# Down projection: the low part of odd w_down chunks is made by negation and an accumulating DMA instead of a Vector subtraction

A Trainium2 kernel in raw Bass, reviewed for correctness before it was run.

## The reference

~~~python
import jax, jax.numpy as jnp
from jax import lax
import numpy as np
D_MODEL = 2048
BATCH = 1
SEQ = 256
DEPTH = 1
MLSTM_HEADS = 8
MLSTM_QK_DIM = D_MODEL // 16
MLSTM_V_DIM = D_MODEL // 8
MLSTM_QK_WIDTH = MLSTM_HEADS * MLSTM_QK_DIM
MLSTM_WIDTH = MLSTM_HEADS * MLSTM_V_DIM
CHUNK = 128
CONV_WIDTH = D_MODEL
CONV_K = 3
D_FF = ((8 * D_MODEL // 3 + 255) // 256) * 256
EPS = 1e-6
IN_SIZES = (MLSTM_QK_WIDTH, MLSTM_QK_WIDTH, MLSTM_WIDTH, MLSTM_WIDTH,
            MLSTM_HEADS, MLSTM_HEADS,
            CONV_WIDTH, CONV_WIDTH, CONV_WIDTH,
            D_MODEL, D_MODEL)
IN_WIDTH = sum(IN_SIZES)
kernel_name = "hybrid_mlstm_shortconv_gated_block"
def rmsnorm(x, g):
    xf = x.astype(jnp.float32)
    r = lax.rsqrt(jnp.mean(xf * xf, axis=-1, keepdims=True) + EPS)
    return (xf * r * g.astype(jnp.float32)).astype(x.dtype)
def split_columns(p):
    idx = []
    acc = 0
    for s in IN_SIZES[:-1]:
        acc += s
        idx.append(acc)
    return jnp.split(p, idx, axis=-1)
def mlstm_chunkwise(q, k, v, i_pre, f_pre):
    bsz, s_len, h, dk = q.shape
    dv = v.shape[-1]
    nc = s_len // CHUNK
    f32 = jnp.float32
    def to_chunks(t):
        return t.astype(f32).reshape(bsz, nc, CHUNK, h, -1).transpose(1, 0, 3, 2, 4)
    def gate_chunks(t):
        return t.astype(f32).reshape(bsz, nc, CHUNK, h).transpose(1, 0, 3, 2)
    log_f = jax.nn.log_sigmoid(f_pre.astype(f32))
    xs = (to_chunks(q), to_chunks(k), to_chunks(v), gate_chunks(i_pre), gate_chunks(log_f))
    causal = jnp.tril(jnp.ones((CHUNK, CHUNK), dtype=bool))
    def step(carry, inp):
        c_state, n_state, m_state = carry
        qc, kc, vc, li, lf = inp
        b = jnp.cumsum(lf, axis=-1)
        g = b[..., -1]
        dmat = b[..., :, None] - b[..., None, :] + li[..., None, :]
        dmat = jnp.where(causal, dmat, -jnp.inf)
        m_inter = b + m_state[..., None]
        m_comb = jnp.maximum(m_inter, jnp.max(dmat, axis=-1))
        w = jnp.exp(dmat - m_comb[..., None])
        scores = jnp.einsum('bhtk,bhsk->bhts', qc, kc) * w
        inter = jnp.exp(m_inter - m_comb)
        num = (jnp.einsum('bhts,bhsv->bhtv', scores, vc)
               + inter[..., None] * jnp.einsum('bhtk,bhkv->bhtv', qc, c_state))
        den = jnp.sum(scores, axis=-1) + inter * jnp.einsum('bhtk,bhk->bht', qc, n_state)
        h_out = num / jnp.maximum(jnp.abs(den), jnp.exp(-m_comb))[..., None]
        a = g[..., None] - b + li
        m_new = jnp.maximum(g + m_state, jnp.max(a, axis=-1))
        decay = jnp.exp(g + m_state - m_new)
        wk = jnp.exp(a - m_new[..., None])
        c_new = decay[..., None, None] * c_state + jnp.einsum('bhs,bhsk,bhsv->bhkv', wk, kc, vc)
        n_new = decay[..., None] * n_state + jnp.einsum('bhs,bhsk->bhk', wk, kc)
        return (c_new, n_new, m_new), h_out
    init = (jnp.zeros((bsz, h, dk, dv), f32), jnp.zeros((bsz, h, dk), f32), jnp.zeros((bsz, h), f32))
    _, hs = lax.scan(step, init, xs)
    return hs.transpose(1, 0, 3, 2, 4).reshape(bsz, s_len, h, dv)
def causal_depthwise_conv(u, w):
    s_len = u.shape[1]
    up = jnp.pad(u, ((0, 0), (CONV_K - 1, 0), (0, 0)))
    y = w[0] * up[:, 0:s_len]
    for j in range(1, CONV_K):
        y = y + w[j] * up[:, j:j + s_len]
    return y
def setup_inputs(seed: int = 0) -> dict:
    key = jax.random.key(seed)
    ks = jax.random.split(key, 16)
    f32 = jnp.float32
    nrm = lambda k, shape, scale: (jax.random.normal(k, shape, f32) * scale).astype(f32)
    x = jax.random.normal(ks[0], (BATCH, SEQ, D_MODEL), f32)
    norm_mix = 1.0 + nrm(ks[1], (DEPTH, D_MODEL), 0.02)
    w_in = nrm(ks[2], (DEPTH, D_MODEL, IN_WIDTH), D_MODEL ** -0.5)
    b_igate = nrm(ks[3], (DEPTH, MLSTM_HEADS), 0.1)
    b_fgate = (jnp.linspace(3.0, 6.0, MLSTM_HEADS, dtype=f32)[None, :]
               + nrm(ks[4], (DEPTH, MLSTM_HEADS), 0.1))
    conv_w = nrm(ks[5], (DEPTH, CONV_K, CONV_WIDTH), CONV_K ** -0.5)
    mh_norm = 1.0 + nrm(ks[6], (DEPTH, MLSTM_WIDTH), 0.02)
    w_branch_a = nrm(ks[7], (DEPTH, MLSTM_WIDTH, D_MODEL), MLSTM_WIDTH ** -0.5)
    w_branch_b = nrm(ks[8], (DEPTH, CONV_WIDTH, D_MODEL), CONV_WIDTH ** -0.5)
    w_out = nrm(ks[9], (DEPTH, D_MODEL, D_MODEL), D_MODEL ** -0.5)
    norm_ffn = 1.0 + nrm(ks[10], (DEPTH, D_MODEL), 0.02)
    w_gate = nrm(ks[11], (DEPTH, D_MODEL, D_FF), D_MODEL ** -0.5)
    w_up = nrm(ks[12], (DEPTH, D_MODEL, D_FF), D_MODEL ** -0.5)
    w_down = nrm(ks[13], (DEPTH, D_FF, D_MODEL), D_FF ** -0.5)
    norm_final = 1.0 + nrm(ks[14], (D_MODEL,), 0.02)
    return {"x": x, "norm_mix": norm_mix, "w_in": w_in, "b_igate": b_igate, "b_fgate": b_fgate,
            "conv_w": conv_w, "mh_norm": mh_norm, "w_branch_a": w_branch_a,
            "w_branch_b": w_branch_b, "w_out": w_out, "norm_ffn": norm_ffn,
            "w_gate": w_gate, "w_up": w_up, "w_down": w_down, "norm_final": norm_final}
def reference(x, norm_mix, w_in, b_igate, b_fgate, conv_w, mh_norm, w_branch_a,
              w_branch_b, w_out, norm_ffn, w_gate, w_up, w_down, norm_final):
    bsz, s_len, _ = x.shape
    for l in range(DEPTH):
        h = rmsnorm(x, norm_mix[l])
        proj = jnp.einsum('bsd,de->bse', h, w_in[l])
        q, k, v, o_pre, i_pre, f_pre, cb, cc, cx, ga, gb = split_columns(proj)
        q = q.reshape(bsz, s_len, MLSTM_HEADS, MLSTM_QK_DIM) * (MLSTM_QK_DIM ** -0.5)
        k = k.reshape(bsz, s_len, MLSTM_HEADS, MLSTM_QK_DIM)
        v = v.reshape(bsz, s_len, MLSTM_HEADS, MLSTM_V_DIM)
        hm = mlstm_chunkwise(q, k, v, i_pre + b_igate[l], f_pre + b_fgate[l])
        hm = hm * lax.rsqrt(jnp.mean(hm * hm, axis=-1, keepdims=True) + EPS)
        hm = hm.reshape(bsz, s_len, MLSTM_WIDTH) * mh_norm[l].astype(jnp.float32)
        hm = (jax.nn.sigmoid(o_pre.astype(jnp.float32)) * hm).astype(x.dtype)
        y_a = jnp.einsum('bse,ed->bsd', hm, w_branch_a[l])
        u = causal_depthwise_conv(cc * cx, conv_w[l])
        y_b = jnp.einsum('bse,ed->bsd', cb * u, w_branch_b[l])
        merged = jax.nn.sigmoid(ga) * y_a + jax.nn.sigmoid(gb) * y_b
        x = x + jnp.einsum('bsd,de->bse', merged, w_out[l])
        hf = rmsnorm(x, norm_ffn[l])
        act = jax.nn.silu(jnp.einsum('bsd,df->bsf', hf, w_gate[l])) * jnp.einsum('bsd,df->bsf', hf, w_up[l])
        x = x + jnp.einsum('bsf,fd->bsd', act, w_down[l])
    return rmsnorm(x, norm_final)
_drawn_inputs = setup_inputs
def setup_inputs(seed=0):
    import zlib
    import numpy as np
    out = dict(_drawn_inputs(seed))
    spreads = {}
    factors = {'b_igate': 64.0, 'mh_norm': 8.0, 'norm_ffn': 4.4, 'norm_final': 7.775}
    for name, (base, spread) in spreads.items():
        noise = np.random.default_rng([zlib.crc32(name.encode()), seed]).standard_normal(out[name].shape)
        drawn = base * np.exp(spread * noise) if base else spread * noise
        out[name] = __import__('jax').numpy.asarray(drawn.astype(out[name].dtype))
    for name, factor in factors.items():
        out[name] = (out[name] * factor).astype(out[name].dtype)
    return out
~~~

## The kernel before

This version passed the check below.

Parts that the change does not touch are left out, as marked.

~~~python
from contextlib import ExitStack
import numpy as np
import concourse.bass as bass
from concourse import mybir
ALU = mybir.AluOpType
ACT = mybir.ActivationFunctionType
AX = mybir.AxisListType
F32 = mybir.dt.float32
F32R = mybir.dt.float32r
P = 128
COLS = 512
RAW_SLOTS = 4
SPLIT_SLOTS = 2
KB = 4
MASKED = -1e30
def starts(turn):
    return isinstance(turn, int) and turn == 0
class Chunk:
    def __init__(self, at, turn=0, stride=0):
        self.at, self.turn, self.stride = at, turn, stride
    def count(self, more):
        return self.at + more + self.turn * self.stride
    def landed(self):
        return 16 * (self.at // RAW_SLOTS + 1) + self.turn * (16 * self.stride // RAW_SLOTS)
    def next(self):
        return Chunk(self.at + 1, self.turn, self.stride)
    @property
    def raw(self):
        return self.at % RAW_SLOTS
    @property
    def split(self):
        return self.at % SPLIT_SLOTS
def hybrid_block(nc, x, norm_mix, w_in, b_igate, b_fgate, conv_w, mh_norm, w_branch_a, w_branch_b,
                 w_out, norm_ffn, w_gate, w_up, w_down, norm_final, out):
    _, SEQ, D = x.shape
    H = b_igate.shape[1]
    DK, DV = D // 16, D // 8
    CHUNK = 128
    RT = SEQ // P
    KC = D // P
    F = w_gate.shape[2]
    FC = F // P
    NB = D // COLS
    FB = F // COLS
    TAPS = conv_w.shape[1]
    EPS = 1e-6
    QK_SCALE = float(DK) ** -0.5
    assert RT == 2 and CHUNK == P and DK == P and KC == 16 and NB == 4 and TAPS == 3
    C_QK, C_V, C_O = 0, 2 * H * DK, 2 * H * DK + H * DV
    C_GATES = C_O + H * DV
    C_CB = C_GATES + 2 * H
    C_CC, C_CX = C_CB + D, C_CB + 2 * D
    C_GA, C_GB = C_CB + 3 * D, C_CB + 4 * D
    BC = KC // KB
    G_QK = 0
    G_V = G_QK + 4 * BC
    G_CONV = G_V + 4 * BC
    G_O = G_CONV + 3 * NB * BC
    G_MERGE = G_O + NB * BC
    G_OUT = G_MERGE + 4 * NB * BC
    G_FFN = G_OUT + NB * BC
    G_DOWN = G_FFN + 2 * FB * BC
    G_END = G_DOWN + FC
    A_V, A_CONV = 4, 8
    A_O = A_CONV + 2 * NB
    A_MERGE = A_O + NB
    A_FFN = A_MERGE + 2 * NB
    V_MERGE = NB
    V_OUT = V_MERGE + 2 * NB
    V_FFN = V_OUT + NB
# ... lines 71 to 76 left out
    with ExitStack() as ctx:
        BASE = -(-nc.sbuf_base // 64) * 64
        CH = KB * COLS * 4
        AT = KC * SEQ * 4
        RING = BASE
# ... lines 82 to 84 left out
        Z = R3 + 2 * AT
# ... lines 86 to 107 left out
        VX = RT * H * (DV + 1) * 4
# ... lines 109 to 115 left out
        PAD = 32 - (TAPS - 1)
# ... lines 117 to 122 left out
        hm = at("hm", [P, RT, COLS], F32, s + 4096)
        s += 8192
        row = lambda name, k, n=RT: at(name, [H, n, P], F32, s + 1024 * k)
        r_a, r_lf, r_t, r_b, r_M, r_bM, r_negM = (row(n, k) for k, n in enumerate(
            ["r_a", "r_lf", "r_t", "r_b", "r_M", "r_bM", "r_negM"]))
        r_emc, r_wk, r_int = row("r_emc", 7), row("r_wk", 8, 1), at("r_int", [H, 1, P], F32, s + 8704)
        neg = at("neg", [64, RT, P], F32R, s + 1024 * 2)
        sel = [at(f"sel{b}", [64, RT, P], F32R, s + 1024 * b) for b in range(2)]
        s += 9216
        inter = at("inter", [P, DV + 1], F32, s)
        num = at("num", [P, DV + 1], F32, s + 1056)
        mT_hi, mT_lo = at("mT_hi", [P, KC, SEQ], F32R, Z), at("mT_lo", [P, KC, SEQ], F32R, Z + AT)
        gate = at("gate", [P, RT, COLS], F32, Z + 2 * AT)
        prod = at("prod", [P, RT, COLS], F32, Z + 2 * AT + 4096)
        merged = at("merged", [P, RT, COLS], F32, Z + 2 * AT + 8192)
        g_final = at("g_final", [P, D], F32, Z)
        y = at("y", [P, RT, D], F32, Z + D * 4)
        sq_y = at("sq_y", [P, D], F32, Z + 3 * D * 4)
        CONST = Z + 2 * AT + 12288
        assert s + 2 * 1056 <= CONST, (s, CONST)
        s = CONST
        ident = at("ident", [P, P], F32, s)
        causal = at("causal", [P, P], F32, s + 512)
        vecT = at("vecT", [P, 96], F32, s + 1024)
        ones = at("ones", [64, P], F32R, s + 1408)
        cols = at("cols", [P, 6, H], F32, s + 1920)
        head_cols = at("head_cols", [P, 2, 6], F32, s + 2112)
        gate_bias = at("gate_bias", [H, 2], F32, s + 2176)
        half = at("half", [P, 2 * H], F32, s + 2208)
        ss = at("ss", [P, 2 * H], F32, s + 2272)
        rstd = at("rstd", [P, 2 * H], F32, s + 2336)
# ... lines 154 to 162 left out
        A_IN, WK, INT, EMC = 0, 2, 3, 4
        V_MIX, V_MH, V_FN, V_TAP = 0, KC, 2 * KC, 3 * KC
        ps = ctx.enter_context(nc.psum_tensor("ps", [P, 8, COLS], F32))
        def sem(name):
            return ctx.enter_context(nc.semaphore(name))
# ... lines 168 to 183 left out
        staged, turned, turned_out = sem("staged"), sem("turned"), sem("turned_out")
        selected, scored, weighed, exped, scores_done = (sem("selected"), sem("scored"), sem("weighed"),
                                                         sem("exped"), sem("scores_done"))
        kw_done, first_done, state_out, h0_done = sem("kw_done"), sem("first_done"), sem("state_out"), sem("h0_done")
        second_done, inter_out = sem("second_done"), sem("inter_out")
        h1_done, den_step = sem("h1_done"), sem("den_step")
        cb_turned, cb_out = sem("cb_turned"), sem("cb_out")
        p_turned, p_copied, p_read = sem("p_turned"), sem("p_copied"), sem("p_read")
        tap_step, u_done, cu_hi, cu_lo = sem("tap_step"), sem("u_done"), sem("cu_hi"), sem("cu_lo")
        h_squared, h_mean, h_rstd, hm_done = sem("h_squared"), sem("h_mean"), sem("h_rstd"), sem("hm_done")
        grp_turned, grp_hi, grp_lo = sem("grp_turned"), sem("grp_hi"), sem("grp_lo")
        m_done, x1_squared, x1_summed, x1_mean, x1_rstd = (sem("m_done"), sem("x1_squared"), sem("x1_summed"),
                                                           sem("x1_mean"), sem("x1_rstd"))
        act_turned, act_out_of = sem("act_turned"), sem("act_out_of")
        a_hi_staged, a_lo_staged = sem("a_hi_staged"), sem("a_lo_staged")
        down_done, y_sum, y_squared, y_total = sem("down_done"), sem("y_sum"), sem("y_squared"), sem("y_total")
        y_mean, y_rstd, y_gained = sem("y_mean"), sem("y_rstd"), sem("y_gained")
        y_left, y_right = sem("y_left"), sem("y_right")
        block = ctx.enter_context(nc.Block())
        GRP_HM, GRP_M, GRP_F = 0, NB, 2 * NB
        HI_HM, HI_M, HI_F = 0, NB * KB, NB * KB + NB
        @block.sync
        def _(sp):
            def load(chunk, source):
                if not (isinstance(chunk.turn, int) and chunk.count(0) < RAW_SLOTS):
                    sp.wait_ge(lo_split, chunk.count(1 - RAW_SLOTS))
                dst = w_raw[:, chunk.raw, :]
                if len(source.shape) == 3:
                    dst = dst.rearrange("p (k n) -> p k n", k=KB)
                sp.dma_start(dst, source).then_inc(raw_landed[chunk.raw], 16)
            def load_block(at_chunk, turn, stride, w, col):
                for q in range(BC):
                    load(Chunk(at_chunk + q, turn, stride), w[:, q * KB:(q + 1) * KB, bass.ds(col, COLS)])
            kp = lambda v: v.rearrange("o (k p) -> (o k) p", p=P)
            def load_x(g):
                sp.dma_start(xn[:, :, g * COLS:(g + 1) * COLS],
# ... lines 220 to 254 left out
            load(Chunk(G_OUT + BC), w_out_k[:, 0:KB, COLS:2 * COLS])
            sp.wait_ge(lo_used, G_OUT)
            sp.dma_start(x1[:], x_rows).then_inc(x_again, 16)
            for q in range(1, BC):
# ... lines 259 to 264 left out
            load_ffn(0)
            sp.wait_ge(lo_used, G_FFN)
            sp.dma_start(g_final[:], norm_final.rearrange("(a n) -> a n", a=1).to_broadcast([P, D])).then_inc(
                final_landed, 16)
# ... lines 269 to 281 left out
        def _(pool):
            pool.memset(ident[:], 0.0).then_inc(setup, 1)
            pool.memset(causal[:], 0.0).then_inc(setup, 1)
            pool.wait_ge(setup, 2)
            pool.affine_select(out=ident[:], in_=ident[:], compare_op=ALU.not_equal, fill=1.0, base=0,
                               pattern=[[-1, P]], channel_multiplier=1).then_inc(setup, 1)
            pool.memset(half[:], -0.5).then_inc(setup, 1)
            pool.memset(ones[:].bitcast(F32), 1.0).then_inc(setup2, 1)
            pool.affine_select(out=causal[:], in_=causal[:], compare_op=ALU.is_ge, fill=MASKED, base=0,
                               pattern=[[1, P]], channel_multiplier=-1).then_inc(setup2, 1)
            pool.memset(ones_p[:], 1.0).then_inc(setup2, 1)
            pool.memset(wg[:].bitcast(F32), 0.0).then_inc(setup2, 1)
            pool.memset(neg[:].bitcast(F32), 0.0).then_inc(setup2, 1)
            def rstd_of(mean, source, total, result, squared, width, done):
                nc.gpsimd.tensor_scalar(out=total, in0=source, scalar1=1.0 / width, scalar2=EPS,
                                        op0=ALU.mult, op1=ALU.add).then_inc(mean, 1)
                pool.wait_ge(mean, squared)
                nc.gpsimd.tensor_tensor(out=result, in0=total, in1=half[:, 0:result.shape[1]],
                                        op=ALU.pow).then_inc(done, 1)
            pool.wait_ge(setup, 4)
            for r in range(RT):
                pool.wait_ge(x_squared, r + 1)
                rstd_of(x_mean, ssx[:, 0, r:r + 1], ssx[:, 1, r:r + 1], r_x[:, 0, r:r + 1], r + 1, D, x_rstd)
            pool.wait_ge(x_lo_done, KC)
            pool.wait_ge(gw_lo, 1)
            pool.memset(vx[:, :, :, DV:DV + 1], 1.0).then_inc(setup2, 1)
            pool.memset(pT[:, :, PAD:PAD + TAPS - 1], 0.0).then_inc(setup2, 1)
            qk_heads = qk[:].rearrange("p r (g n) -> p g r n", g=2)
            def stage(i):
                for b in range(2):
                    if not starts(i):
                        pool.wait_ge(h1_done, i * 2 + b - 1)
                    nc.gpsimd.tensor_copy(head_qk[:, b, :, :].rearrange("p (g r) n -> p g r n", g=2),
                                          qk_heads[:, :, :, bass.ds((i * 2 + b) * DK, DK)])
                    nc.gpsimd.tensor_copy(head_cols[:, b, :], cols[:, :, i * 2 + b]).then_inc(staged, 1)
            pool.wait_ge(act_out, A_V)
            pool.wait_ge(cols_ready, 1)
            stage(0)
            with pool.Fori(1, NB) as i:
                stage(i)
            pool.wait_ge(h_squared, RT * H)
            rstd_of(h_mean, ss[:], ss[:], rstd[:], 1, DV, h_rstd)
            pool.wait_ge(x1_summed, 1)
            rstd_of(x1_mean, sums[:], sums[:], r_x[:, 1, :], 1, D, x1_rstd)
            for r in range(RT):
                pool.wait_ge(y_total, r + 1)
                rstd_of(y_mean, sums[:, r:r + 1], ssx[:, 1, r:r + 1], r_x[:, 0, r:r + 1], r + 1, D, y_rstd)
        @block.scalar
        def _(act):
            copy = lambda o, i, **kw: nc.scalar.activation(o, i, ACT.Copy, **kw)
            def split(chunk):
                act.wait_ge(raw_landed[chunk.raw], chunk.landed())
                if not (isinstance(chunk.turn, int) and chunk.count(0) < SPLIT_SLOTS):
                    act.wait_ge(hi_used, chunk.count(1 - SPLIT_SLOTS))
                    act.wait_ge(lo_split, chunk.count(1 - SPLIT_SLOTS))
                copy(w_hi[:, chunk.split, :], w_raw[:, chunk.raw, :]).then_inc(hi_split, 1)
            def take(chunk, pair, dst, func=ACT.Copy):
                act.wait_ge(lo_used, chunk.count(1))
                for r in range(RT):
                    last = nc.scalar.activation(dst[:, r, :], ps[:, 2 * pair + r, :], func, scale=r_x[:, 0, r:r + 1])
                last.then_inc(act_out, 1)
            bank_kt = lambda b0: ps[:, b0:b0 + 2, :].rearrange("p b (k t) -> p (b k) t", k=2)
            def group_hi(n, dst, k0, step, scale_at=None):
                act.wait_ge(grp_turned, n)
                src = bank_kt(4)
                if scale_at is None:
                    copy(dst[:, bass.ds(k0, KB), :], src).then_inc(grp_hi, 1)
                    return
                for k in range(KB):
                    c = scale_at + k0 + k
                    copy(dst[:, k0 + k, :], src[:, k, :], scale=vecT[:, c:c + 1]).then_inc(grp_hi, 1)
            def x_high(g, ks=range(KB)):
                for k in ks:
# ... lines 355 to 357 left out
                    copy(xT_hi[:, c, :], bank_kt(4 + 2 * (g % 2))[:, k, :],
                         scale=vecT[:, V_MIX + c:V_MIX + c + 1]).then_inc(x_hi_done, 1)
            act.wait_ge(vec_turned, 1)
            copy(vecT[:], ps[:, 2, 0:96]).then_inc(vec_ready, 1)
            act.wait_ge(vec_ready, 1)
            x_high(0, range(2))
            act.wait_ge(half_landed, 16)
            copy(w_hi[:, 0, 0:CH // 8], w_raw[:, 0, 0:CH // 8]).then_inc(half_hi, 1)
            x_high(0, range(2, KB))
            act.wait_ge(raw_landed[0], 16)
            copy(w_hi[:, 0, CH // 8:], w_raw[:, 0, CH // 8:]).then_inc(hi_split, 1)
            def qk_turn(i):
                for n in range(2):
# ... lines 371 to 407 left out
            def gate_rows_2():
                act.wait_ge(rows_dve, 17)
                nc.scalar.activation(r_wk[:, 0, :], r_a[:, 0, :], ACT.Exp, bias=r_negM[:, 0, P - 1:P])
                nc.scalar.activation(r_int[:, 0, :], r_negM[:, 1, :], ACT.Exp, bias=r_bM[:, 0, P - 1:P])
                nc.scalar.activation(r_emc[:], r_bM[:], ACT.Exp, scale=-1.0).then_inc(rows_act, 1)
                copy(neg[0:H, :, :], r_negM[:]).then_inc(neg_hi, 1)
            def v_turn(i):
                for n in range(2):
                    for q in range(BC):
# ... lines 417 to 421 left out
                        if starts(i) and n == 0 and q == 2:
                            gate_rows_2()
                    act.wait_ge(lo_used, c.count(1))
                    for r in range(RT):
                        last = copy(vx[:, r, bass.ds(i * 4 + n * 2, 2), 0:DV],
# ... lines 427 to 432 left out
            def p_taken(d):
                act.wait_ge(p_turned, d + 1)
                if not starts(d):
                    act.wait_ge(cu_lo, d)
                copy(pT[:, :, 32:32 + SEQ], bank_kt(6)).then_inc(p_copied, 1)
                for k in range(KB):
                    last = copy(uT[:, k, :], bank_kt(6)[:, k, :],
                                scale=vecT[:, bass.ds(V_TAP + (TAPS - 1) * KC + k + d * KB, 1)])
                last.then_inc(p_read, 1)
            def cu_high(d):
                act.wait_ge(u_done, d + 1)
                copy(cuT_hi[:, bass.ds(d * KB, KB), :], uT[:]).then_inc(cu_hi, 1)
            def conv_turn(i):
                first = starts(i)
# ... lines 447 to 454 left out
                for j in range(3 * BC):
# ... lines 456 to 459 left out
                    if j == 2:
# ... lines 461 to 463 left out
                        for b in range(2):
                            act.wait_ge(turned, i * 2 + b + 1)
                            copy(head_qkT[:, b, 0:2, :], ps[:, 6 + b, 0:2 * P], scale=QK_SCALE)
                            copy(head_qkT[:, b, 2:4, :], ps[:, 6 + b, 2 * P:4 * P]).then_inc(turned_out, 1)
                    if j == 3:
                        if not first:
# ... lines 470 to 477 left out
                    if j == 5:
                        act.wait_ge(cb_turned, i + 1)
                        if not first:
                            act.wait_ge(u_done, i)
                        copy(cbT[:], bank_kt(6)).then_inc(cb_out, 1)
                    if j == 6:
                        state(0)
# ... lines 485 to 552 left out
            def act_taken(d):
                act.wait_ge(act_turned, d + 1)
                copy(actT[:, bass.ds(d * KB, KB), :], bank_kt(4)).then_inc(act_out_of, 1)
            def ffn_turn(i):
                first = starts(i)
                for j in range(2 * BC):
# ... lines 559 to 563 left out
                        else:
                            act_taken(i - 1)
                    if j == 3:
                        act.wait_ge(lo_used, c.count(1))
                        if first:
                            act.wait_ge(x1_rstd, 1)
                        else:
                            act.wait_ge(dve_out, V_FFN + i)
                        for r in range(RT):
                            last = nc.scalar.activation(gate[:, r, :], ps[:, r, :], ACT.Silu, scale=r_x[:, 1, r:r + 1])
                        last.then_inc(act_out, 1)
            def stage(chunk):
                if not (isinstance(chunk.turn, int) and chunk.count(0) < G_DOWN + 2):
                    act.wait_ge(lo_used, chunk.count(-1))
                copy(a_hi[:, chunk.split, :], actT[:, chunk.count(-G_DOWN), :]).then_inc(a_hi_staged, 1)
            def down_turn(i, last=False):
                for n in range(RAW_SLOTS):
                    c = Chunk(G_DOWN + n, i, RAW_SLOTS)
                    if not (last and n == RAW_SLOTS - 1):
                        split(c.next())
                        if starts(i) and n == 0:
                            act_taken(FB - 1)
                        stage(c.next())
            ffn_turn(0)
            ffn_turn(1)
            act.wait_ge(act_out_of, 1)
            stage(Chunk(G_DOWN))
            with act.Fori(2, FB) as i:
                ffn_turn(i)
            down_turn(0)
            with act.Fori(1, FC // RAW_SLOTS - 1) as i:
                down_turn(i)
            down_turn(FC // RAW_SLOTS - 1, last=True)
            for r in range(RT):
                for n in range(NB):
                    act.wait_ge(y_sum, r * NB + n + 1)
                    if r > 0:
                        act.wait_ge(y_total, r)
                    nc.scalar.activation(sq_y[:, n * COLS:(n + 1) * COLS], x1[:, r, n * COLS:(n + 1) * COLS],
                                         ACT.Square, accum_out=ss1[:, r, n:n + 1]).then_inc(y_squared, 1)
                act.wait_ge(y_rstd, r + 1)
                for n in range(NB // 2):
                    act.wait_ge(y_gained, r * (NB // 2) + n + 1)
                    part = y[:, r, (NB // 2 + n) * COLS:(NB // 2 + n + 1) * COLS]
                    copy(part, part, scale=r_x[:, 0, r:r + 1]).then_inc(y_right, 1)
        @block.vector
        def _(dve):
            V = nc.vector
            def split(chunk):
                dve.wait_ge(hi_split, chunk.count(1))
                if not (isinstance(chunk.turn, int) and chunk.count(0) < SPLIT_SLOTS):
                    dve.wait_ge(lo_used, chunk.count(1 - SPLIT_SLOTS))
                V.tensor_tensor(w_lo[:, chunk.split, :], w_raw[:, chunk.raw, :],
                                w_hi[:, chunk.split, :].bitcast(F32), ALU.subtract).then_inc(lo_split, 1)
            bank_kt = lambda b0: ps[:, b0:b0 + 2, :].rearrange("p b (k t) -> p (b k) t", k=2)
            def group_lo(n, steps, dst, hi, k0, scale_at=None):
# ... lines 620 to 657 left out
            with dve.Fori(1, 4) as i:
                for q in range(BC):
                    split(Chunk(G_QK + q, i, BC).next())
            def step(ins, n):
                ins.then_inc(rows_dve, 1)
                dve.wait_ge(rows_dve, n)
            def gate_rows_1():
# ... lines 665 to 672 left out
                V.scalar_tensor_tensor(out=r_a[:], in0=r_a[:], scalar=gate_bias[:, 0:1], in1=r_t[:], op0=ALU.add,
                                       op1=ALU.add).then_inc(rows_dve, 1)
                step(V.scalar_tensor_tensor(out=r_lf[:], in0=r_lf[:], scalar=gate_bias[:, 1:2], in1=r_b[:],
                                            op0=ALU.add, op1=ALU.add), 7)
                V.scalar_tensor_tensor(out=r_t[:], in0=r_lf[:], scalar=-1.0, in1=r_lf[:], op0=ALU.mult,
                                       op1=ALU.min).then_inc(rows_dve, 1)
            def gate_rows_2():
# ... lines 680 to 684 left out
                V.tensor_tensor_scan(r_b[:, 0, :], row_ones, r_lf[:, 0, :], 0.0, ALU.mult,
                                     ALU.add).then_inc(rows_dve, 1)
                step(V.tensor_tensor_scan(r_b[:, 1, :], row_ones, r_lf[:, 1, :], 0.0, ALU.mult, ALU.add), 11)
                step(V.tensor_tensor(r_a[:], r_a[:], r_b[:], ALU.subtract), 12)
                step(V.tensor_tensor_scan(r_M[:, 0, :], row_ones, r_a[:, 0, :], 0.0, ALU.mult, ALU.max), 13)
                step(V.tensor_tensor(r_bM[:, 0, :], r_M[:, 0, :], r_b[:, 0, :], ALU.add), 14)
                step(V.tensor_tensor_scan(r_M[:, 1, :], row_ones, r_a[:, 1, :], r_bM[:, 0, P - 1:P], ALU.mult,
                                          ALU.max), 15)
                V.tensor_tensor(r_bM[:, 1, :], r_M[:, 1, :], r_b[:, 1, :], ALU.add).then_inc(rows_dve, 1)
                V.tensor_scalar(out=r_negM[:], in0=r_M[:], scalar1=-1.0, scalar2=None,
                                op0=ALU.mult).then_inc(rows_dve, 1)
            for q in range(BC):
# ... lines 697 to 702 left out
                if q == 3:
                    dve.wait_ge(neg_hi, 1)
                    V.tensor_tensor(neg[32:32 + H, :, :], r_negM[:], neg[0:H, :, :].bitcast(F32),
                                    ALU.subtract).then_inc(neg_lo, 1)
                    V.tensor_tensor(pick[:], ident[0:64, 0:H], ident[0:64, 32:32 + H], ALU.add).then_inc(neg_lo, 1)
            with dve.Fori(1, 4) as i:
                for q in range(BC):
# ... lines 710 to 732 left out
            def conv_turn(i):
# ... lines 734 to 746 left out
                STEPS = 7
# ... lines 748 to 757 left out
                for j in range(3 * BC):
# ... lines 759 to 776 left out
                    if j == 3:
                        for b in range(2):
                            dve.wait_ge(scored, i * 2 + b + 1)
                            V.tensor_tensor(head_w[:, b, :, :], ps[:, 6 + b, 2 * P:4 * P].rearrange("p (r t) -> p r t", r=RT),
                                            causal[:].rearrange("p (o t) -> p o t", o=1).to_broadcast([P, RT, P]),
                                            ALU.add).then_inc(weighed, 1)
                        for b in range(2):
                            dve.wait_ge(exped, i * 2 + b + 1)
# ... lines 785 to 800 left out
                    if j == 9:
                        h_second(1)
                dve.wait_ge(lo_used, c.count(1))
                dve.wait_ge(act_out, A_CONV + 2 + i * 2)
                for r in range(RT):
# ... lines 806 to 831 left out
            def merge_turn(i):
                first = starts(i)
                for j in range(4 * BC):
# ... lines 835 to 841 left out
                    if j == 3 + BC:
                        dve.wait_ge(lo_used, c.count(1))
                        dve.wait_ge(act_out, A_MERGE + 1 + i * 2)
                        V.tensor_tensor(prod[:], ps[:, 2:4, :], gate[:], ALU.mult).then_inc(dve_out, 1)
                dve.wait_ge(lo_used, c.count(1))
                dve.wait_ge(act_out, A_MERGE + 2 + i * 2)
                if not first:
                    dve.wait_ge(grp_turned, i + GRP_M)
                V.tensor_tensor(merged[:], ps[:, 2:4, :], gate[:], ALU.mult).then_inc(dve_out, 1)
                dve.wait_ge(dve_out, V_MERGE + 2 + i * 2)
                V.tensor_tensor(merged[:], merged[:], prod[:], ALU.add).then_inc(m_done, 1)
            merge_turn(0)
            with dve.Fori(1, NB) as i:
                merge_turn(i)
            for n in range(NB):
                for q in range(BC):
                    c = Chunk(G_OUT + n * BC + q)
                    split(c.next())
                    if q == 1:
                        if n == 0:
                            group_lo(GRP_F, HI_M + NB - 1, mT_lo, mT_hi, (NB - 1) * KB)
                        else:
                            group_lo(GRP_F + n, HI_F + (n - 1) * KB, fT_lo, fT_hi, (n - 1) * KB, V_FN)
                dve.wait_ge(lo_used, c.count(1))
                if n == 0:
                    dve.wait_ge(x_again, 16)
                part = x1[:, :, n * COLS:(n + 1) * COLS]
                V.tensor_tensor(part, ps[:, 2 * (n % 2):2 * (n % 2) + 2, :], part, ALU.add).then_inc(dve_out, 1)
            def ffn_turn(i):
                first = starts(i)
                for j in range(2 * BC):
                    c = Chunk(G_FFN + j, i, 2 * BC)
                    split(c.next())
                    if first and j == 0:
                        dve.wait_ge(x1_squared, RT * NB)
                        V.tensor_reduce(sums[:], ss1[:], axis=AX.X, op=ALU.add).then_inc(x1_summed, 1)
                    if first and j == 1:
                        group_lo(GRP_F + NB, HI_F + (NB - 1) * KB, fT_lo, fT_hi, (NB - 1) * KB, V_FN)
                dve.wait_ge(lo_used, c.count(1))
                dve.wait_ge(act_out, A_FFN + 1 + i)
                if not first:
# ... lines 883 to 886 left out
                last.then_inc(dve_out, 1)
            def stage(chunk):
                dve.wait_ge(a_hi_staged, chunk.count(1 - G_DOWN))
                if not (isinstance(chunk.turn, int) and chunk.count(0) < G_DOWN + 2):
                    dve.wait_ge(lo_used, chunk.count(-1))
                V.tensor_tensor(a_lo[:, chunk.split, :], actT[:, chunk.count(-G_DOWN), :],
                                a_hi[:, chunk.split, :].bitcast(F32), ALU.subtract).then_inc(a_lo_staged, 1)
            ffn_turn(0)
            ffn_turn(1)
            stage(Chunk(G_DOWN))
            with dve.Fori(2, FB) as i:
                ffn_turn(i)
            def down_turn(i, last=False):
                for n in range(RAW_SLOTS):
                    c = Chunk(G_DOWN + n, i, RAW_SLOTS)
                    if last and n == RAW_SLOTS - 2:
                        stage(c.next())
                        split(c.next())
                    elif not (last and n == RAW_SLOTS - 1):
                        split(c.next())
                        stage(c.next())
            down_turn(0)
            with dve.Fori(1, FC // RAW_SLOTS - 1) as i:
                down_turn(i)
            down_turn(FC // RAW_SLOTS - 1, last=True)
            dve.wait_ge(final_landed, 16)
            for r in range(RT):
                block_of = lambda t, n: t[:, r, n * COLS:(n + 1) * COLS]
                def gained(n):
                    V.tensor_tensor(block_of(y, NB // 2 + n), block_of(x1, NB // 2 + n),
                                    g_final[:, (NB // 2 + n) * COLS:(NB // 2 + n + 1) * COLS],
                                    ALU.mult).then_inc(y_gained, 1)
                for n in range(NB):
                    dve.wait_ge(down_done, r * NB + n + 1)
                    V.tensor_tensor(block_of(x1, n), ps[:, 4 * r + n, :], block_of(x1, n), ALU.add).then_inc(y_sum, 1)
                dve.wait_ge(y_sum, (r + 1) * NB)
                gained(0)
                dve.wait_ge(y_squared, (r + 1) * NB)
                V.tensor_reduce(sums[:, r:r + 1], ss1[:, r, :], axis=AX.X, op=ALU.add).then_inc(y_total, 1)
                gained(1)
                dve.wait_ge(y_rstd, r + 1)
# ... lines 928 to 932 left out
        def _(pe):
            T = nc.tensor
            def project(chunk, banks, hi, lo, q, midway=None):
                rows = lambda part, k, r: part[:, q * KB + k, r * P:(r + 1) * P]
                first = isinstance(chunk.turn, int) and chunk.count(0) == G_QK
                if not first:
                    pe.wait_ge(hi_split, chunk.count(1))
                for k in range(KB):
                    if first:
                        pe.wait_ge(*((half_hi, 1) if k < KB // 2 else (hi_split, 1)))
                        pe.wait_ge(x_lo_done, k + 1)
                    w = w_hi[:, chunk.split, k * COLS:(k + 1) * COLS]
# ... lines 945 to 949 left out
                last.then_inc(hi_used, 1)
                pe.wait_ge(lo_split, chunk.count(1))
                for k in range(KB):
                    w = w_lo[:, chunk.split, k * COLS:(k + 1) * COLS]
                    for r in range(RT):
                        last = T.matmul(ps[:, banks + r, :], rows(hi, k, r), w, start=False,
                                        stop=(q == BC - 1 and k == KB - 1))
                last.then_inc(lo_used, 1)
            def turn_block(source, bank, done, each_bank=False):
                for k in range(KB):
                    for r in range(RT):
# ... lines 961 to 1087 left out
            def merge_turn(i):
                first = starts(i)
                for j in range(4 * BC):
                    q = j % BC
                    if j == 0:
                        pe.wait_ge(act_out, A_MERGE - 1 if first else A_MERGE + i * 2)
                    if j == BC:
                        if first:
# ... lines 1096 to 1142 left out
            def ffn_turn(i, d=None):
                first = starts(i)
                for j in range(2 * BC):
                    if j == 0:
                        pe.wait_ge(*((dve_out, V_FFN - 1) if first else (act_out, A_FFN + i)))
                    if j == BC:
                        pe.wait_ge(dve_out, V_FFN + i)
                    if first and j == BC - 1:
                        pe.wait_ge(grp_lo, GRP_F + NB)
                    project(Chunk(G_FFN + j, i, 2 * BC), 2 * (j // BC), fT_hi, fT_lo, j % BC)
                    if j == 1:
                        if first:
                            pe.wait_ge(dve_out, V_FFN)
                            pe.wait_ge(grp_lo, GRP_F + NB - 1)
                            turn_block(x1[:, :, (NB - 1) * COLS:NB * COLS], 4, grp_turned)
                        else:
                            turn_act(i - 1)
            ffn_turn(0)
            ffn_turn(1)
            with pe.Fori(2, FB) as i:
                ffn_turn(i)
            def down_parts(chunk):
                h, l = a_hi[:, chunk.split, :], a_lo[:, chunk.split, :]
                tile = lambda part, r: part[:, r * P:(r + 1) * P]
                cols_of = lambda w, n: w[:, chunk.split, n * COLS:(n + 1) * COLS]
                def high(r, ns, start=False):
                    for n in ns:
                        T.matmul(ps[:, 4 * r + n, :], tile(h, r), cols_of(w_hi, n), start=start, stop=False)
                    for n in ns:
                        ins = T.matmul(ps[:, 4 * r + n, :], tile(l, r), cols_of(w_hi, n), start=False, stop=False)
                    return ins
                def low(r, ns, stop=False):
                    for n in ns:
                        ins = T.matmul(ps[:, 4 * r + n, :], tile(h, r), cols_of(w_lo, n), start=False, stop=stop)
                    return ins
                return high, low
            ALL = range(NB)
            def down(chunk):
                high, low = down_parts(chunk)
                pe.wait_ge(hi_split, chunk.count(1))
                pe.wait_ge(a_lo_staged, chunk.count(1 - G_DOWN))
                high(0, ALL)
                high(1, ALL).then_inc(hi_used, 1)
                pe.wait_ge(lo_split, chunk.count(1))
                low(0, ALL)
                low(1, ALL).then_inc(lo_used, 1)
            high, low = down_parts(Chunk(G_DOWN))
            pe.wait_ge(act_out, A_FFN + FB)
            pe.wait_ge(hi_split, G_DOWN + 1)
            pe.wait_ge(a_lo_staged, 1)
            high(0, (0, 1), start=True)
            high(1, (2, 3), start=True)
            turn_act(FB - 1)
            high(0, (2, 3), start=True)
            pe.wait_ge(lo_split, G_DOWN + 1)
            low(0, ALL)
            low(1, (2, 3))
            pe.wait_ge(act_out_of, FB)
            high(1, (0, 1), start=True).then_inc(hi_used, 1)
            low(1, (0, 1)).then_inc(lo_used, 1)
            for n in range(1, RAW_SLOTS):
                down(Chunk(G_DOWN + n))
            with pe.Fori(1, FC // RAW_SLOTS - 1) as i:
                for n in range(RAW_SLOTS):
                    down(Chunk(G_DOWN + n, i, RAW_SLOTS))
            last_turn = [Chunk(G_DOWN + n, FC // RAW_SLOTS - 1, RAW_SLOTS) for n in range(RAW_SLOTS)]
            for chunk in last_turn[:-2]:
                down(chunk)
            for r in range(RT):
                for chunk in last_turn[-2:]:
                    high, low = down_parts(chunk)
                    if r == 0:
                        pe.wait_ge(hi_split, chunk.count(1))
                        pe.wait_ge(a_lo_staged, chunk.count(1 - G_DOWN))
                    if chunk is not last_turn[-1]:
                        high(r, ALL)
                        if r == 0:
                            pe.wait_ge(lo_split, chunk.count(1))
                        low(r, ALL)
                        continue
                    for n in ALL:
                        high(r, (n,))
                        if r == 0 and n == 0:
                            pe.wait_ge(lo_split, chunk.count(1))
                        low(r, (n,), stop=True).then_inc(down_done, 1)
_INS = ["x", "norm_mix", "w_in", "b_igate", "b_fgate", "conv_w", "mh_norm", "w_branch_a", "w_branch_b",
        "w_out", "norm_ffn", "w_gate", "w_up", "w_down", "norm_final"]
def kernel(**inputs):
    import concourse.bacc as bacc
    from concourse.bass_utils import run_bass_kernel_spmd
    nc = bacc.Bacc("TRN2", target_bir_lowering=False, num_devices=1)
    arrays, args = {}, []
    for name in _INS:
        a = np.ascontiguousarray(inputs[name])
        arrays[f"in_{name}"] = a
        args.append(nc.dram_tensor(f"in_{name}", a.shape, mybir.dt.from_np(a.dtype), kind="ExternalInput").ap())
    out = nc.dram_tensor("out_y", inputs["x"].shape, F32, kind="ExternalOutput").ap()
    hybrid_block(nc, *args, out)
    r = run_bass_kernel_spmd(nc, [arrays], core_ids=[0])
    return r.results[0]["out_y"]
~~~

## The change

The down projection needs a high and a low float32r part of every w_down chunk, and the Vector engine made every low part by subtraction. From chunk 3 on, odd chunks take another path. ScalarE writes the negated rounded chunk into one of two `w_sum` slots, and a GpSimd-queue DMA adds the original weights from DRAM, leaving the remainder there. The Vector engine then only stages activations and advances `lo_split` for those chunks, and TensorE reads `w_sum` after waiting on a semaphore kept per slot.

~~~diff
--- before.py
+++ after.py
@@ -134,8 +134,10 @@
         mT_hi, mT_lo = at("mT_hi", [P, KC, SEQ], F32R, Z), at("mT_lo", [P, KC, SEQ], F32R, Z + AT)
         gate = at("gate", [P, RT, COLS], F32, Z + 2 * AT)
         prod = at("prod", [P, RT, COLS], F32, Z + 2 * AT + 4096)
         merged = at("merged", [P, RT, COLS], F32, Z + 2 * AT + 8192)
+        SUM_SLOTS = 2
+        w_sum = at("w_sum", [P, SUM_SLOTS, CH // 4], F32R, R3)
         g_final = at("g_final", [P, D], F32, Z)
         y = at("y", [P, RT, D], F32, Z + D * 4)
         sq_y = at("sq_y", [P, D], F32, Z + 3 * D * 4)
         CONST = Z + 2 * AT + 12288
@@ -195,13 +197,16 @@
         m_done, x1_squared, x1_summed, x1_mean, x1_rstd = (sem("m_done"), sem("x1_squared"), sem("x1_summed"),
                                                            sem("x1_mean"), sem("x1_rstd"))
         act_turned, act_out_of = sem("act_turned"), sem("act_out_of")
         a_hi_staged, a_lo_staged = sem("a_hi_staged"), sem("a_lo_staged")
+        neg_done, summed = sem("neg_done"), [sem(f"summed{n}") for n in range(SUM_SLOTS)]
         down_done, y_sum, y_squared, y_total = sem("down_done"), sem("y_sum"), sem("y_squared"), sem("y_total")
         y_mean, y_rstd, y_gained = sem("y_mean"), sem("y_rstd"), sem("y_gained")
         y_left, y_right = sem("y_left"), sem("y_right")
         block = ctx.enter_context(nc.Block())
         GRP_HM, GRP_M, GRP_F = 0, NB, 2 * NB
+        SUM_FIRST = 3
+        by_sum = lambda n, i: n % 2 == 1 and not (starts(i) and n < SUM_FIRST)
         HI_HM, HI_M, HI_F = 0, NB * KB, NB * KB + NB
         @block.sync
         def _(sp):
             def load(chunk, source):
@@ -322,8 +327,12 @@
             pool.wait_ge(h_squared, RT * H)
             rstd_of(h_mean, ss[:], ss[:], rstd[:], 1, DV, h_rstd)
             pool.wait_ge(x1_summed, 1)
             rstd_of(x1_mean, sums[:], sums[:], r_x[:, 1, :], 1, D, x1_rstd)
+            for c in range(SUM_FIRST, FC, 2):
+                pool.wait_ge(neg_done, (c - SUM_FIRST) // 2 + 1)
+                nc.gpsimd.dma_start(out=w_sum[:, c // 2 % SUM_SLOTS, :], in_=w_down_k[:, c, :],
+                                    accum_op=ALU.add).then_inc(summed[c // 2 % SUM_SLOTS], 16)
             for r in range(RT):
                 pool.wait_ge(y_total, r + 1)
                 rstd_of(y_mean, sums[:, r:r + 1], ssx[:, 1, r:r + 1], r_x[:, 0, r:r + 1], r + 1, D, y_rstd)
         @block.scalar
@@ -575,16 +584,23 @@
             def stage(chunk):
                 if not (isinstance(chunk.turn, int) and chunk.count(0) < G_DOWN + 2):
                     act.wait_ge(lo_used, chunk.count(-1))
                 copy(a_hi[:, chunk.split, :], actT[:, chunk.count(-G_DOWN), :]).then_inc(a_hi_staged, 1)
+            def negate(n, i):
+                c = Chunk(G_DOWN + n + 2, i, RAW_SLOTS)
+                act.wait_ge(raw_landed[c.raw], c.landed())
+                act.wait_ge(lo_used, G_DOWN if starts(i) else c.count(1 - 2 * SUM_SLOTS))
+                copy(w_sum[:, (n + 2) // 2 % SUM_SLOTS, :], w_raw[:, c.raw, :], scale=-1.0).then_inc(neg_done, 1)
             def down_turn(i, last=False):
                 for n in range(RAW_SLOTS):
                     c = Chunk(G_DOWN + n, i, RAW_SLOTS)
                     if not (last and n == RAW_SLOTS - 1):
                         split(c.next())
                         if starts(i) and n == 0:
                             act_taken(FB - 1)
                         stage(c.next())
+                    if n % 2 == 1 and not (last and n == RAW_SLOTS - 1):
+                        negate(n, i)
             ffn_turn(0)
             ffn_turn(1)
             act.wait_ge(act_out_of, 1)
             stage(Chunk(G_DOWN))
@@ -898,11 +914,13 @@
                 ffn_turn(i)
             def down_turn(i, last=False):
                 for n in range(RAW_SLOTS):
                     c = Chunk(G_DOWN + n, i, RAW_SLOTS)
-                    if last and n == RAW_SLOTS - 2:
+                    if by_sum(n + 1, i):
                         stage(c.next())
-                        split(c.next())
+                        dve.wait_ge(hi_split, c.count(2))
+                        dve.wait_ge(neg_done, i * 2 + (1 if n == 2 else 0))
+                        dve.sem_inc(lo_split, 1)
                     elif not (last and n == RAW_SLOTS - 1):
                         split(c.next())
                         stage(c.next())
             down_turn(0)
@@ -1160,31 +1178,37 @@
             ffn_turn(0)
             ffn_turn(1)
             with pe.Fori(2, FB) as i:
                 ffn_turn(i)
-            def down_parts(chunk):
+            def down_parts(chunk, n=0):
+                low_part, own = (w_sum, n // 2) if by_sum(n, chunk.turn) else (w_lo, chunk.split)
                 h, l = a_hi[:, chunk.split, :], a_lo[:, chunk.split, :]
                 tile = lambda part, r: part[:, r * P:(r + 1) * P]
-                cols_of = lambda w, n: w[:, chunk.split, n * COLS:(n + 1) * COLS]
+                cols_of = lambda w, n: w[:, own if w is low_part else chunk.split, n * COLS:(n + 1) * COLS]
                 def high(r, ns, start=False):
                     for n in ns:
                         T.matmul(ps[:, 4 * r + n, :], tile(h, r), cols_of(w_hi, n), start=start, stop=False)
                     for n in ns:
                         ins = T.matmul(ps[:, 4 * r + n, :], tile(l, r), cols_of(w_hi, n), start=False, stop=False)
                     return ins
                 def low(r, ns, stop=False):
                     for n in ns:
-                        ins = T.matmul(ps[:, 4 * r + n, :], tile(h, r), cols_of(w_lo, n), start=False, stop=stop)
+                        ins = T.matmul(ps[:, 4 * r + n, :], tile(h, r), cols_of(low_part, n), start=False, stop=stop)
                     return ins
                 return high, low
             ALL = range(NB)
-            def down(chunk):
-                high, low = down_parts(chunk)
+            def low_ready(chunk, n):
+                if by_sum(n, chunk.turn):
+                    pe.wait_ge(summed[n // 2], chunk.turn * 16 + (16 if n == RAW_SLOTS - 1 else 0))
+                else:
+                    pe.wait_ge(lo_split, chunk.count(1))
+            def down(chunk, n):
+                high, low = down_parts(chunk, n)
                 pe.wait_ge(hi_split, chunk.count(1))
                 pe.wait_ge(a_lo_staged, chunk.count(1 - G_DOWN))
                 high(0, ALL)
                 high(1, ALL).then_inc(hi_used, 1)
-                pe.wait_ge(lo_split, chunk.count(1))
+                low_ready(chunk, n)
                 low(0, ALL)
                 low(1, ALL).then_inc(lo_used, 1)
             high, low = down_parts(Chunk(G_DOWN))
             pe.wait_ge(act_out, A_FFN + FB)
@@ -1200,31 +1224,31 @@
             pe.wait_ge(act_out_of, FB)
             high(1, (0, 1), start=True).then_inc(hi_used, 1)
             low(1, (0, 1)).then_inc(lo_used, 1)
             for n in range(1, RAW_SLOTS):
-                down(Chunk(G_DOWN + n))
+                down(Chunk(G_DOWN + n), n)
             with pe.Fori(1, FC // RAW_SLOTS - 1) as i:
                 for n in range(RAW_SLOTS):
-                    down(Chunk(G_DOWN + n, i, RAW_SLOTS))
+                    down(Chunk(G_DOWN + n, i, RAW_SLOTS), n)
             last_turn = [Chunk(G_DOWN + n, FC // RAW_SLOTS - 1, RAW_SLOTS) for n in range(RAW_SLOTS)]
-            for chunk in last_turn[:-2]:
-                down(chunk)
+            for n, chunk in enumerate(last_turn[:-2]):
+                down(chunk, n)
             for r in range(RT):
-                for chunk in last_turn[-2:]:
-                    high, low = down_parts(chunk)
+                for own, chunk in enumerate(last_turn[-2:], RAW_SLOTS - 2):
+                    high, low = down_parts(chunk, own)
                     if r == 0:
                         pe.wait_ge(hi_split, chunk.count(1))
                         pe.wait_ge(a_lo_staged, chunk.count(1 - G_DOWN))
                     if chunk is not last_turn[-1]:
                         high(r, ALL)
                         if r == 0:
-                            pe.wait_ge(lo_split, chunk.count(1))
+                            low_ready(chunk, own)
                         low(r, ALL)
                         continue
                     for n in ALL:
                         high(r, (n,))
                         if r == 0 and n == 0:
-                            pe.wait_ge(lo_split, chunk.count(1))
+                            low_ready(chunk, own)
                         low(r, (n,), stop=True).then_inc(down_done, 1)
 _INS = ["x", "norm_mix", "w_in", "b_igate", "b_fgate", "conv_w", "mh_norm", "w_branch_a", "w_branch_b",
         "w_out", "norm_ffn", "w_gate", "w_up", "w_down", "norm_final"]
 def kernel(**inputs):
~~~

## The check

The check is the build for the chip, then a run in the instruction-level simulator with its race detector on. The run must end, and the outputs must be finite and agree with the reference within bounds. The ways it can end:

A. it passes
B. a data race: two accesses to the same memory (SBUF, PSUM or DRAM) that nothing orders, a PSUM bank conflict among them
C. a semaphore race: a wait that different increments can meet, or an increment or clear that is not ordered with a wait and can change what the wait sees
D. deadlock or hang: instructions wait on each other for ever, whether the build finds the cycle, the simulator stops, or the run times out
E. NaN or inf turns up in an output or on the way
F. wrong values: finite, but they differ from the reference by more than the check allows
G. a read of memory that was never written or still holds another tile's data, or an access out of bounds
H. the build refuses the kernel: no space, an operand or instruction that the hardware rules do not allow, or a check of the builder such as low-precision accumulation
I. the chip stops the program with an error

## The review, before the run

Sizes: F=5632, FC=44, FB=11, G_DOWN=264. Chunk numbers below are relative to G_DOWN.

**Counts on the new path.** `negate(n, i)` handles chunk 4i+n+2, so the chunks are 3, 5, …, 43, which is 21 increments of `neg_done`. The Pool loop `range(SUM_FIRST, FC, 2)` also has 21 trips. Its wait `(c - SUM_FIRST) // 2 + 1` gives 2i+1 for chunk 4i+3 and 2i for chunk 4i+1. DVE waits on the same values. Safe.

**Slots.** ACT uses `(n + 2) // 2 % SUM_SLOTS`, Pool uses `c // 2 % SUM_SLOTS`, and PE uses `n // 2`. All three give slot 1 for chunk 4i+3 and slot 0 for chunk 4i+1. `cols_of` keeps `chunk.split` for `w_hi`. Safe.

**`summed`.** Chunk 4i+3 is DMA number i+1 on slot 1, and PE waits for 16i+16. Chunk 4i+1 is DMA number i on slot 0, and PE waits for 16i. Chunk 43 waits for 176, its slot's eleventh DMA. Each semaphore has one DMA in flight, because the next negation waits for PE to use the slot. Safe.

**Reuse of `w_sum`.** `c.count(1 - 2 * SUM_SLOTS)` means the chunk four earlier has finished its low matmuls. PE had already waited for that chunk's DMA, so ACT overwrites a finished slot. The first use waits for `lo_used >= G_DOWN`, which fits R3 holding the FFN operand. The map of R3 is not shown. `w_sum` takes 16 KiB of R3's 32 KiB.

**Reuse of `w_raw`.** The load four chunks later waits on `lo_split`. DVE advances it for an odd chunk only after `hi_split` and `neg_done`, so both ACT reads are covered if the count means what it says.

**Deadlock.** `negate(3, i)` needs chunk 4i+1 used, and the preceding `stage` already needs chunk 4i+2 used. Raw chunk 4i+5 needs `lo_split` of chunk 4i+1, which depends only on earlier work. Pool depends on nothing later. No cycle found. The last turn skips chunk 44 on every engine.

**Numerics.** Scaling by -1 is exact and rounding is symmetric, so `w_sum` starts as -w_hi and the add gives the same remainder as before.

**DMA legality.** Accumulation and a cast to float32r are each tied to the GpSimd queue, and this DMA is issued there. Whether both are accepted in one transfer is not shown.

**Least trusted: `dve.sem_inc(lo_split, 1)`.** `lo_split` used to advance only on completion of a Vector `tensor_tensor`. Now even chunks advance it on engine completion, while odd chunks advance it from a bare semaphore instruction. The Trainium skill's PSUM page says semaphore operations run on the sequencer, which waits for earlier instructions to be dispatched but not to complete.

Take turn 0. DVE issues `split` for chunk 2, whose completion should bring `lo_split` to 267. It then issues `stage(2)` and `stage(3)`, waits, and executes `sem_inc`, meant as 268. The waits in between are `a_hi_staged` for chunks 2 and 3, `lo_used` up to 266, `hi_split` 268 and `neg_done` 1. ACT's split of chunk 3 waits only for `lo_split` 266, and PE's low pass on chunk 1 needs only chunk 1. None of these implies that chunk 2's subtraction has finished.

So 267 can be reached by either increment. PE's `pe.wait_ge(lo_split, chunk.count(1))` for chunk 2 and the sync wait before chunk 6 is loaded both use 267. If `sem_inc` lands first, PE may read an unfinished `w_lo`, or the load may overwrite raw data still being read. The pattern repeats for every even chunk followed by an odd one.

Typical timing hides it: two ACT passes of about 1.9 µs separate the events, against about 2.3 µs for the subtraction. A happens-before checker need not accept timing. If it treats all increments from one engine as ordered, the version passes. A drain, or attaching the increment to a completing Vector instruction, would close the gap.

Chances: A 37%, B 6%, C 41%, D 2%, E 1%, F 3%, G 2%, H 7%, I 1%.

Forecast: C

## The result

The version failed with a semaphore race.

~~~text
SemaphoreRace: DVE (I-3138) increments semaphore 107:lo_split from 267 to 268 and is not ordered after SP (I-7836)'s wait for it >= 267, which can be met by DVE (I-3129) (incremented it to 267) and also by this update: on hardware the wait may pass after either.
~~~

## The repair

A later version passed the same check. Against the failing version:

~~~diff
--- before.py
+++ after.py
@@ -913,18 +913,19 @@
             with dve.Fori(2, FB) as i:
                 ffn_turn(i)
             def down_turn(i, last=False):
                 for n in range(RAW_SLOTS):
                     c = Chunk(G_DOWN + n, i, RAW_SLOTS)
                     if by_sum(n + 1, i):
                         stage(c.next())
                         dve.wait_ge(hi_split, c.count(2))
                         dve.wait_ge(neg_done, i * 2 + (1 if n == 2 else 0))
+                        dve.wait_ge(lo_split, c.count(1))
                         dve.sem_inc(lo_split, 1)
                     elif not (last and n == RAW_SLOTS - 1):
                         split(c.next())
                         stage(c.next())
             down_turn(0)
             with dve.Fori(1, FC // RAW_SLOTS - 1) as i:
                 down_turn(i)
             down_turn(FC // RAW_SLOTS - 1, last=True)
             dve.wait_ge(final_landed, 16)
~~~

## Why

**The fault.** The failing version advances one counting semaphore, `lo_split`, in two ways on the Vector engine. Even chunks advance it when a subtraction completes, through `.then_inc(lo_split, 1)` in `split`. Odd chunks from chunk 3 on advance it with the bare `dve.sem_inc(lo_split, 1)`. Nothing makes the bare increment wait for the preceding subtraction.

**The arithmetic.** BC=4, NB=4 and FB=11 give G_DOWN=264. Chunk numbers below are relative to it. An update from 266 to 267 is meant to say that chunk 2's subtraction is done, and one from 267 to 268 that chunk 3 is settled. By these values the tool's I-3129 is chunk 2's subtraction, and I-3138 is the `sem_inc` for chunk 3 (turn 0, n=2).

The SP wait in the message is `sp.wait_ge(lo_split, chunk.count(1 - RAW_SLOTS))`. It equals 267 when `chunk.count(0)` is 270, which is chunk 6. That load refills `w_raw` slot 270 % 4 = 2, the slot chunk 2's subtraction reads (266 % 4 = 2).

**The missing order.** In turn 0 the Vector engine issues chunk 2's `split`, `stage(2)`, `stage(3)`, two waits, and then the increment. The waits on the way are these:
- `a_hi_staged` at 3 and 4, and `hi_split` at 268, which count ScalarE copies.
- `lo_used` up to 266, which covers TensorE's low passes through chunk 1.
- `neg_done` at 1, which is chunk 3's negation.

The one `lo_split` wait in ScalarE's split of chunk 3 is for 266. No path therefore starts from the completion of chunk 2's subtraction. The `sem_inc` may raise 266 to 267 while that subtraction is in flight, and SP's wait passes too early. This is what the tool reports: the wait can be met by I-3129 "and also by this update".

In the simulated order I-3129 did come first, since the tool says it "incremented it to 267". The objection concerns the order the code guarantees.

Two other waits use 267 in the same way. TensorE's `pe.wait_ge(lo_split, chunk.count(1))` for chunk 2 guards its read of `w_lo`. ScalarE's `act.wait_ge(lo_split, chunk.count(1 - SPLIT_SLOTS))` for chunk 4 guards its overwrite of the `w_hi` slot that chunk 2's subtraction reads. Why the tool named the SP wait first is not settled.

**The repair.** It is a single line, `dve.wait_ge(lo_split, c.count(1))`, placed before the `sem_inc`. For n=2 in turn 0 it waits for 267. In general it waits for 4i+265 (n=0) or 4i+267 (n=2), the value that the preceding even chunk's subtraction produces. The bare increment can then only take the count onward from a value the subtraction has already reached, so only chunk 2's subtraction can be the update that first satisfies a wait for 267.

This cures the fault. The count again means that every subtraction up to that number has completed, which protects the SP load, the TensorE read and the ScalarE overwrite alike. The wait cannot deadlock on itself, because the subtraction it waits for was issued earlier on the same engine.

The repair leaves the rest as it was: the accumulating DMA, the `summed` and `neg_done` counts, the `w_sum` slots and TensorE's `low_ready`. The repaired version passes with all of them, so none of them had to change to pass the check.

**Not settled.** No run shows wrong values from the failing version. Whether a drain, or hanging the increment on `stage(3)`'s subtraction, would also pass is not run.

## On a chip

It could do harm on a chip. The Trainium skill's PSUM page says a semaphore operation runs on the sequencer, which waits only for earlier instructions to be dispatched, so the count can reach 267 while chunk 2's subtraction is still running; chunk 6's load could then overwrite `w_raw` under it, or TensorE could read an unfinished `w_lo`. No run shows how often the timing would allow this, and the ScalarE work required before the increment should make it unlikely when the Vector engine is not behind.

## The review in hindsight

The review named the fault, the two increments and the SP wait that the tool reported. The deciding step was to list every wait between chunk 2's `split` and the `sem_inc`, and to conclude: "None of these implies that chunk 2's subtraction has finished." It then turned this into a number: "So 267 can be reached by either increment."

It also rightly declined to let the two ScalarE passes in between stand in for an order.

Two small flaws remain. "The pattern repeats for every even chunk followed by an odd one" is slightly too wide: chunk 1 in turn 0 is excluded by `SUM_FIRST`, so the pair of chunks 0 and 1 still uses two subtractions. The review also listed the waits at 267 as TensorE's and SP's. It left out ScalarE's split of chunk 4, whose `lo_split` wait is 268 - 1 = 267 and guards `w_hi`.

A was left close behind at 37%, because the review did not know whether the checker treats all increments from one engine as ordered. The run answers that: it does not for a bare increment after an engine completion.

## What to carry to other kernels

When a step that signalled by completing an engine instruction is replaced by a bare semaphore increment, check that the increment cannot overtake completions still pending on the same engine. Program order does not ensure it: the sequencer waits for dispatch, not for completion. List every wait between the last counted engine instruction and the bare increment, and ask whether any of them implies that this instruction has completed. If none does, and no explicit drain stands between them, the count no longer tells what has completed. Here a wait on the same semaphore for the previous value repaired it; when using such a wait, check that no other increment can meet it early.
